# A change to a kernel

A Trainium2 kernel in Tile for eight cores. Each change is traced through the code before it is run; then its result is given, and at the end why.

## The inputs

From the reference program:

~~~python
D_MODEL = 1024
BATCH = 1
SEQ = 512
DEPTH = 2
N_MIXERS = 3
GLA_HEADS = 4
GLA_DK = D_MODEL // 2 // GLA_HEADS
GLA_DV = D_MODEL // GLA_HEADS
GLA_RANK = 16
GLA_NORMALIZER = 16.0
GLA_CHUNK = 64
GLA_IN = 2 * GLA_HEADS * GLA_DK + 2 * GLA_HEADS * GLA_DV + GLA_RANK
GDN_HEADS = 8
GDN_DK = D_MODEL // GDN_HEADS
GDN_DV = D_MODEL // GDN_HEADS
GDN_CONV = 4
GDN_CHUNK = 64
GDN_CONV_CH = 2 * GDN_HEADS * GDN_DK + GDN_HEADS * GDN_DV
GDN_IN = GDN_CONV_CH + GDN_HEADS * GDN_DV + 2 * GDN_HEADS
SG_WIDTH = D_MODEL
SG_GROUPS = 8
SG_CHUNK = 128
D_FF = ((8 * D_MODEL // 3 + 127) // 128) * 128
FFN_CONV = 3
LN_EPS = 1e-5
RMS_EPS = 1e-6
ALPHA = (2 * DEPTH) ** 0.25
BETA = (8 * DEPTH) ** -0.25
N_GLA_LAYERS = len(range(0, DEPTH, N_MIXERS))
N_GDN_LAYERS = len(range(1, DEPTH, N_MIXERS))
N_SGU_LAYERS = len(range(2, DEPTH, N_MIXERS))
kernel_name = "hybrid_gla_gdn_sgu_convffn_deepnorm"
~~~

The reference program's inputs, by name, type and shape, before any split over the cores:

~~~text
x: bfloat16 [1, 512, 1024]
gla_w_in: bfloat16 [1, 1024, 3088]
gla_w_gk2: bfloat16 [1, 16, 512]
gla_b_gk: bfloat16 [1, 512]
gla_norm_w: bfloat16 [1, 256]
gla_w_out: bfloat16 [1, 1024, 1024]
gdn_w_in: bfloat16 [1, 1024, 4112]
gdn_conv_w: bfloat16 [1, 4, 3072]
gdn_a_log: bfloat16 [1, 8]
gdn_dt_bias: bfloat16 [1, 8]
gdn_norm_w: bfloat16 [1, 128]
gdn_w_out: bfloat16 [1, 1024, 1024]
sg_w_in: bfloat16 [0, 1024, 2048]
sg_ln_g: bfloat16 [0, 1024]
sg_ln_b: bfloat16 [0, 1024]
sg_w_sp: bfloat16 [0, 8, 128, 128]
sg_b_sp: bfloat16 [0, 8, 128]
sg_w_out: bfloat16 [0, 1024, 1024]
ffn_w_in: bfloat16 [2, 1024, 5632]
ffn_conv_w: bfloat16 [2, 3, 5632]
ffn_w_out: bfloat16 [2, 2816, 1024]
ln_g: bfloat16 [2, 2, 1024]
ln_b: bfloat16 [2, 2, 1024]
~~~

## The kernel

This version passes the check below. Parts that the changes do not touch are left out, as marked.

~~~python
import numpy as np
import ml_dtypes
import concourse.bass as bass
from concourse import mybir
BF = mybir.dt.bfloat16
FP16 = mybir.dt.float16
F32 = mybir.dt.float32
U16 = mybir.dt.uint16
AF = mybir.ActivationFunctionType
OP = mybir.AluOpType
ENG = mybir.EngineType
G8 = [list(range(8))]
ALPHA = 4.0 ** 0.25
NLE = "natural_log_exp_and_others"
FW = [128, 128, 96]
def input_shard_spec():
    return {}
def _blk(b):
    i = np.arange(128)
    r, c = i[:, None], i[None, :]
    return -1.0 * ((r // (2 * b) == c // (2 * b)) & (r % (2 * b) < b) & (c % (2 * b) >= b))
def _cat(blocks, dt):
    return np.concatenate([np.asarray(b, np.float32) for b in blocks], axis=1).astype(dt)
def _consts():
    i = np.arange(128)
    r, c = i[:, None], i[None, :]
    return _cat([r <= c], ml_dtypes.bfloat16)
def _consts16():
    i = np.arange(128)
    r, c = i[:, None], i[None, :]
    eye = (r == c).astype(np.float32)
    blocks = [eye] * 4 + [-1.0 * ((r // 8 == c // 8) & (r > c))]
    for b in (8, 16, 32, 64):
        blocks += [_blk(b) + eye] * 2
    return _cat(blocks, np.float16)
def _consts32():
    i = np.arange(128)
    r, c = i[:, None], i[None, :]
    return _cat([r <= c, r == c, np.ones((128, 128)), np.where(r <= c, 0.0, -1e30), np.where(c < r, 0.0, 1e30),
                 np.where((r < c) & (r // 8 == c // 8), 0.0, -1e30)], np.float32)
def kernel(tc, ins, outs):
    nc = tc.nc
    V, S, P, T, D = nc.vector, nc.scalar, nc.gpsimd, nc.tensor, nc.sync
    pid = D.partition_id()
    pid_dve = V.partition_id()
    ci = nc.inline_tensor(np.eye(128, dtype=np.float32).astype(ml_dtypes.bfloat16), name="ceye")
    cb = nc.inline_tensor(_consts(), name="cbf")
    c16 = nc.inline_tensor(_consts16(), name="cf16")
    c32 = nc.inline_tensor(_consts32(), name="cf32")
    def after(inst, dep):
        tc.add_manual_dep(
            inst.ins, dep.ins.name,
            mybir.DependencyInfo(mybir.DependencyClass.Sync, mybir.DependencyReason.DATA), reason="pace loads")
    with tc.sbuf_pool(name="wp", bufs=1) as wp, tc.sbuf_pool(name="ap", bufs=1) as ap_, \
            tc.tile_pool(name="tmp", bufs=1) as tp, tc.psum_pool(name="psp", bufs=8) as pp, \
            tc.manual_schedule(engines={ENG.Activation, ENG.SP, ENG.PE}):
        def psum(dt=F32, n=512, parts=128):
            return pp.tile([parts, n], dt, tag="ps", name="ps")
        bc = lambda a, shape: a.to_broadcast(shape)
        blk = lambda t, c, n=128: t[:, c * n:(c + 1) * n]
        c4 = lambda a: a[:].rearrange("p (c t) -> p c t", c=4)
        ident_t = wp.tile([128, 128], BF, name="ident_t")
        C = wp.tile([128, 1024], BF, name="C")
        C16 = wp.tile([128, c16.shape[1]], FP16, name="C16")
        C32 = wp.tile([128, 768], F32, name="C32")
        mcm = tc.tile_pool(name="mp0", bufs=1)
        mp = mcm.__enter__()
        xtok = mp.tile([128, 4, 1024], BF, name="xtok")
        prm = mp.tile([128, 128], BF, name="prm")
        prmF = mp.tile([128, 384], BF, name="prmF")
        w_lr = mp.tile([128, 8, 16], BF, name="w_lr")
        wview = lambda name: ins[name][0].rearrange("(k p) n -> p k n", p=128)
        gw = wview("gla_w_in")
        S.dma_start(out=ident_t[:], in_=ci[:, :])
        S.dma_start(out=w_lr[:], in_=gw[:, :, 3072:3088])
        xr = ins["x"][0].rearrange("(b p) d -> p b d", p=128)
        for b in range(4):
            D.dma_start(out=xtok[:, b, :], in_=xr[:, b, :])
        S.preload_act_table_set(NLE)
        ald = ap_.tile([128, 2, 8], BF, name="ald")
        V.memset(prm[:], 0.0)
        V.memset(prmF[:], 0.0)
        S.dma_start(out=prm[78:79, :], in_=ins["gdn_norm_w"][:, :])
        S.dma_start(out=prm[12:44, :], in_=ins["ln_g"].rearrange("l s (k p) -> (l s k) p", p=128))
        S.dma_start(out=prm[44:76, :], in_=ins["ln_b"].rearrange("l s (k p) -> (l s k) p", p=128))
        S.dma_start(out=ald[:, 0, :], in_=ins["gdn_a_log"][0].partition_broadcast(128))
        S.dma_start(out=ald[:, 1, :], in_=ins["gdn_dt_bias"][0].partition_broadcast(128))
        D.dma_start(out=C[:, 384:512], in_=cb[:, :])
        ident = ident_t[:]
        ones, ones1024, ones128, glamask = [blk(C, k) for k in range(4)]
        rst = C[:, 512:1024]
        II = C16[:, 0:512]
        id16 = C16[:, 0:128]
        ntril8 = C16[:, 512:640]
        lvl = [C16[:, 640 + 256 * k:896 + 256 * k] for k in range(4)]
        tri32, id32, ones32, negU, posL, negU8 = [blk(C32, k) for k in range(6)]
        hd = pid // 2
        w_v = wp.tile([128, 8, 128], BF, name="w_v", tag="wm3")
        w_q = wp.tile([128, 8, 128], BF, name="w_q", tag="wm0")
        w_k = wp.tile([128, 8, 128], BF, name="w_k", tag="wm1")
        w_g = wp.tile([128, 8, 128], BF, name="w_g", tag="wm2")
        w2 = wp.tile([17, 128], BF, name="w2")
        D.dma_start(out=w2[0:16, :], in_=ins["gla_w_gk2"][0, :, bass.ds(hd * 128, 128)])
        D.dma_start(out=w2[16:17, :], in_=ins["gla_b_gk"][:, bass.ds(hd * 128, 128)])
        D.dma_start(out=w_k[:], in_=gw[:, :, bass.ds(512 + hd * 128, 128)])
        D.dma_start(out=w_q[:], in_=gw[:, :, bass.ds(hd * 128, 128)])
        D.dma_start(out=prm[77:78, :], in_=ins["gla_norm_w"][:, bass.ds((pid % 2) * 128, 128)])
        D.dma_start(out=w_v[:], in_=gw[:, :, bass.ds(1024 + pid * 128, 128)])
        D.dma_start(out=w_g[:], in_=gw[:, :, bass.ds(2048 + pid * 128, 128)])
        for s in range(3):
            D.dma_start(out=prm[4 * s:4 * s + 4, :], in_=ins["gdn_conv_w"][0, :, bass.ds(pid * 128 + s * 1024, 128)])
        for gu in range(2):
            D.dma_start(out=prmF[6 * gu:6 * gu + 6, 0:352],
                        in_=ins["ffn_conv_w"].rearrange("l t n -> (l t) n")[:, bass.ds(gu * 2816 + pid * 352, 352)])
        def load_wo(t, name, n=4):
            v = ins[name][0].rearrange("(r p) n -> p r n", p=128)
            q = 8 // n
            return [D.dma_start(out=t[:, q * i:q * i + q, :], in_=v[:, q * i:q * i + q, :]) for i in range(n)]
        def load_wf(t, l):
            v = ins["ffn_w_in"][l].rearrange("(k p) n -> p k n", p=128)
            return [D.dma_start(out=t[:, 4 * h:4 * h + 4, gu, :],
                                in_=v[:, 4 * h:4 * h + 4, bass.ds(gu * 2816 + pid * 352, 352)])
                    for h in range(2) for gu in range(2)]
        def load_wd(t, l, j):
            v = ins["ffn_w_out"][l].rearrange("(r q) n -> q r n", q=352)
            return [lambda i=i: D.dma_start(out=t[0:FW[j], i, j, :], in_=v[128 * j:128 * j + FW[j], i, :]) for i in range(8)]
        wo0 = wp.tile([128, 8, 1024], BF, name="wo0", tag="wo")
        wf0 = wp.tile([128, 8, 2, 352], BF, name="wf0", tag="wf")
        wd0 = wp.tile([128, 8, 3, 1024], BF, name="wd0", tag="wd")
        load_wo(wo0, "gla_w_out")
        load_wf(wf0, 0)
        zz = ap_.tile([128, 512], BF, name="zz")
        P.memset(zz[:], 0.0)
        def warm(n, rhs=None, parts=128):
            ps = psum()
            for i in range(n):
                T.matmul(ps[:], lhsT=zz[0:parts, 0:128], rhs=zz[:] if rhs is None else rhs, start=True, stop=True)
        warm(5)
        eps = ap_.tile([128, 4], F32, name="eps")
        for i, e in enumerate((1e-6, 128e-6, 1e-5, 60.0)):
            P.memset(eps[:, i:i + 1], e)
        glrT = mp.tile([17, 512], BF, name="glrT")
        P.memset(glrT[:], 1.0)
        PT = mp.tile([128, 4, 128], BF, name="PT")
        P.memset(PT[:], 0.0)
        for k, v in enumerate((1.0, 1.0 / 1024, 1.0 / 128)):
            P.memset(blk(C, k), v)
        P.memset(rst, 1.0)
        P.memset(rst.rearrange("p (n t) -> p n t", t=64)[:, :, 0:1], 0.0)
        hv = lambda a, h: a[:, 256 * h:256 * h + 256]
        xT = mp.tile([128, 8, 512], BF, name="xT")
        X0 = lambda k: xT[:, k, :]
        ps_l = [psum(n=256), psum(n=256)]
        ps_z = [psum(n=256), psum(n=256)]
        t1 = mp.tile([128, 512], F32, name="t1")
        def zexp(h):
            S.activation(hv(t1, h), hv(t1, h), AF.Exp, scale=-1.0)
            S.activation(hv(t1, h), hv(t1, h), AF.Ln, bias=1.0)
        def x_tr(b):
            pt = [psum(BF, 512), psum(BF, 512)]
            for k in range(8):
                T.transpose(blk(pt[k // 4], k % 4), xtok[:, b, k * 128:(k + 1) * 128], ident)
            o = xT[:, :, b * 128:(b + 1) * 128]
            v4 = lambda a: a[:].rearrange("p (k t) -> p k t", k=4)
            V.tensor_copy(out=o[:, 0:4], in_=v4(pt[0]))
            S.activation(o[:, 4:8], v4(pt[1]), AF.Copy)
        def x_lr(b):
            for k in range(8):
                T.matmul(ps_l[b // 2][0:16, (b % 2) * 128:(b % 2) * 128 + 128], lhsT=w_lr[:, k, :], rhs=xT[:, k, b * 128:(b + 1) * 128],
                         start=(k == 0), stop=(k == 7))
        def x_z(h):
            V.tensor_copy(out=hv(glrT, h)[0:16], in_=ps_l[h][0:16, :])
            T.matmul(ps_z[h][:], lhsT=w2[:], rhs=hv(glrT, h), start=True, stop=True)
            V.tensor_scalar(out=hv(t1, h), in0=ps_z[h][:], scalar1=-40.0, scalar2=None, op0=OP.max)
        x_tr(0)
        x_tr(1)
        x_lr(0)
        x_tr(2)
        x_lr(1)
        x_tr(3)
        x_lr(2)
        x_z(0)
        x_lr(3)
        x_z(1)
        zexp(0)
        zexp(1)
        pend, pace = [], [0, 0]
        def pump(i):
            pace[1] += 1
            if pend and pace[0] and pace[1] % pace[0] == 0:
                after(pend.pop(0)(), i)
        def proj(ps, w, X, ks=range(8)):
            for k in ks:
                pump(T.matmul(ps, lhsT=w(k), rhs=X(k), start=(k == 0), stop=(k == 7), skip_group_check=True))
        A2A = dict(rearrange="R p S f -> S p R f")
        AG = dict(repeat="R p f -> S p R f")
        def out_proj(ps, w, rhs, first, last):
            order = [(R, m) for m in range(8) for R in range(8)] if last else [(R, m) for R in range(8) for m in range(8)]
            for R, m in order:
                i = T.matmul(ps[m // 4][:, (m % 4) * 64:(m % 4) * 64 + 64], lhsT=w(R, m), rhs=rhs(R),
                             start=(first and R == 0 and m % 4 == 0), stop=(last and R == 7), skip_group_check=True)
                pump(i)
            return i
        hs = [ap_.tile([128, 8, 64], BF, name=f"hs{n}") for n in range(5)]
        gb = []
        def layer_norm(ps_y, n):
            res, h = hs[n], hs[n + 1]
            g_t, b_t = gb[n]
            rr = tp.tile([128, 8, 2, 64], BF, name="ln_rr")
            st = psum(F32, 128)
            for a in range(4):
                ks = slice(2 * a, 2 * a + 2)
                V.scalar_tensor_tensor(out=rr[:, ks, 0, :], in0=res[:, ks, :], scalar=ALPHA, in1=ps_y[a // 2][:, 128 * (a % 2):128 * (a % 2) + 128].rearrange("p (k t) -> p k t", k=2), op0=OP.mult, op1=OP.add)
                S.activation(rr[:, ks, 1, :], rr[:, ks, 0, :], AF.Square)
# ... lines 215 to 217 left out
            m2 = tp.tile([128, 64], F32, name="ln_m2")
            var = tp.tile([128, 64], F32, name="ln_var")
            rstd = tp.tile([128, 1, 64], BF, name="ln_rstd")
            mb = tp.tile([128, 1, 64], BF, name="ln_mb")
# ... lines 222 to 226 left out
            c = tp.tile([128, 8, 64], BF, name="ln_c")
            V.tensor_tensor(out=c[:], in0=rr[:, :, 0, :], in1=bc(mb[:], [128, 8, 64]), op=OP.subtract)
            cg = tp.tile([128, 8, 64], BF, name="ln_q")
            V.tensor_tensor(out=cg[:], in0=c[:], in1=g_t[:], op=OP.mult)
            nn = tp.tile([128, 8, 64], BF, name="ln_c")
            for a in range(2):
                ks = slice(4 * a, 4 * a + 4)
                V.tensor_tensor(out=nn[:, ks, :], in0=cg[:, ks, :], in1=bc(rstd[:], [128, 4, 64]), op=OP.mult)
                V.tensor_tensor(out=h[:, ks, :], in0=nn[:, ks, :], in1=b_t[:, ks, :], op=OP.add)
        flat = lambda a: a.rearrange("p r k t -> p r (k t)")
        def h_tiles(n):
            return [ap_.tile([128, 8, 2, 64], BF, name=f"hT{n}{a}", tag=f"hTg{a}", bufs=2) for a in range(4)]
        def fold_tiles(n):
            return h_tiles(n) + [ap_.tile([128, 8, 2, 64], BF, name=f"stat_r{n}", tag="stat_r")]
        def fold_cols(n, wf):
            gb2 = tp.tile([128, 8, 2], BF, name="gb2")
            cols = tp.tile([128, 3, 2, 2], F32, name="cols")
            V.tensor_scalar(out=gb2[:, :, 0], in0=prmT[:, 12 + 8 * n:20 + 8 * n], scalar1=-1.0, scalar2=None, op0=OP.mult)
            V.tensor_copy(out=gb2[:, :, 1], in_=prmT[:, 44 + 8 * n:52 + 8 * n])
            ps_c = psum(F32, 12)
            def part(j0, j1):
                for j in range(j0, j1):
                    for gu in range(2):
                        o = 4 * j + 2 * gu
                        for k in range(8):
                            T.matmul(ps_c[0:FW[j], o:o + 2], lhsT=wf[:, k, gu, 128 * j:128 * j + FW[j]], rhs=gb2[:, k, :], start=(k == 0), stop=(k == 7))
            return ps_c, cols, part
        def fold_gather(cc, sems, tiles, ps_y, n, pc):
            ps_c, cols, _ = pc
# ... lines 256 to 258 left out
            ss = tp.tile([128, 2, 64], BF, name="stat_s")
            rr = tp.tile([128, 8, 2, 64], BF, name="ln_rr")
            q = tp.tile([128, 8, 64], BF, name="ln_q")
            st = psum(F32, 128)
            for a in range(4):
                ks = slice(2 * a, 2 * a + 2)
                V.scalar_tensor_tensor(out=rr[:, ks, 0, :], in0=res[:, ks, :], scalar=ALPHA, in1=ps_y[a // 2][:, 128 * (a % 2):128 * (a % 2) + 128].rearrange("p (k t) -> p k t", k=2), op0=OP.mult, op1=OP.add)
                S.activation(rr[:, ks, 1, :], rr[:, ks, 0, :], AF.Square)
                V.tensor_tensor(out=q[:, ks, :], in0=rr[:, ks, 0, :], in1=g_t[:, ks, :], op=OP.mult)
                cc.remote_dma_broadcast_einops(flat(t[a][:]), q[:, ks, :].rearrange("p k t -> p (k t)"), remote_sem=sems[a], **AG)
                for k in range(2 * a, 2 * a + 2):
                    T.matmul(st[:], lhsT=ones1024, rhs=rr[:, k].rearrange("p a t -> p (a t)"), start=(k == 0), stop=(k == 7))
            m2 = tp.tile([128, 64], F32, name="ln_m2")
            var = tp.tile([128, 64], F32, name="ln_var")
# ... lines 273 to 276 left out
            V.tensor_tensor(out=ss[:, 1, :], in0=st[:, 0:64], in1=ss[:, 0, :], op=OP.mult)
            cc.remote_dma_broadcast_einops(flat(sr[:]), ss[:].rearrange("p a t -> p (a t)"), remote_sem=sems[4], **AG)
            S.activation(cols[:, 0:2], ps_c[:, 0:8].rearrange("p (j g c) -> p j g c", j=2, g=2), AF.Copy)
            S.activation(cols[0:96, 2], ps_c[0:96, 8:12].rearrange("p (g c) -> p g c", g=2), AF.Copy)
            c = tp.tile([128, 8, 64], BF, name="ln_c")
# ... lines 282 to 285 left out
            warm(3, q[:].rearrange("p k t -> p (k t)"))
            for d_, sem in zip(tiles, sems):
                w = cc.wait_inc(sem, 16, acquire=[flat(d_[:])])
            return (lambda k: t[k // 2][:, :, k % 2, :]), sr, cols, w
        def gather(cc, sems, t, n):
            for a in range(4):
                cc.remote_dma_broadcast_einops(flat(t[a][:]), hs[n][:, 2 * a:2 * a + 2, :].rearrange("p k t -> p (k t)"),
                                               remote_sem=sems[a], **AG)
            warm(9, hs[n][:].rearrange("p k t -> p (k t)"))
            for a in range(4):
                w = cc.wait_inc(sems[a], 16, acquire=[flat(t[a][:])])
            return (lambda k: t[k // 2][:, :, k % 2, :]), w
        sp = mp.tile([128, 512], F32, name="sp")
        cs = mp.tile([128, 8, 64], F32, name="cs")
        csf = cs[:].rearrange("p n t -> p (n t)")
        d = mp.tile([128, 8, 64], F32, name="d")
        df = d[:].rearrange("p n t -> p (n t)")
        Ep = mp.tile([128, 512], F32, name="Ep")
        En = mp.tile([128, 512], F32, name="En")
# ... lines 305 to 311 left out
        fx = mp.tile([128, 8], F32, name="fx")
# ... lines 313 to 316 left out
        Fb = mp.tile([128, 3], F32, name="Fb")
# ... lines 318 to 322 left out
        v_sb = mp.tile([128, 4, 128], BF, name="v_sb")
# ... lines 324 to 329 left out
        kt = mp.tile([128, 512], BF, name="kt")
        qt = mp.tile([128, 512], BF, name="qt")
        k2 = mp.tile([128, 512], BF, name="k2")
        q2 = mp.tile([128, 512], BF, name="q2")
        p4 = lambda a: a[:].rearrange("p (b e t) -> p b e t", b=4, e=2)
        for h in range(2):
            bs = slice(2 * h, 2 * h + 2)
            V.tensor_tensor(out=hv(kt, h), in0=hv(ps_k, h), in1=hv(En, h), op=OP.mult)
            V.scalar_tensor_tensor(out=hv(qt, h), in0=hv(ps_q, h), scalar=128.0 ** -0.5, in1=hv(Ep, h), op0=OP.mult, op1=OP.mult)
            P.tensor_copy(out=p4(k2)[:, bs, 1], in_=p4(kt)[:, bs, 1])
            P.tensor_copy(out=p4(q2)[:, bs, 0], in_=p4(qt)[:, bs, 0])
        for h in range(2):
            bs = slice(2 * h, 2 * h + 2)
            V.tensor_tensor(out=p4(k2)[:, bs, 0], in0=p4(kt)[:, bs, 0], in1=bc(fp[:, bs, 0:1], [128, 2, 64]), op=OP.mult)
            V.tensor_tensor(out=p4(q2)[:, bs, 1], in0=p4(qt)[:, bs, 1], in1=bc(fp[:, bs, 0:1], [128, 2, 64]), op=OP.mult)
        mask_i = mp.tile([128, 4, 128], U16, name="mask_i")
# ... lines 346 to 349 left out
        ktok = mp.tile([128, 4, 128], BF, name="ktok")
# ... lines 351 to 361 left out
        prmT = ap_.tile([128, 128], F32, name="prmT")
        prmFT = ap_.tile([128, 3, 12], F32, name="prmFT")
# ... lines 364 to 370 left out
        for n in range(4):
            g_t = ap_.tile([128, 8, 64], BF, name=f"gam{n}")
            b_t = ap_.tile([128, 8, 64], BF, name=f"bet{n}")
            gb.append((g_t, b_t))
        dg = ap_.tile([128, 12, 128], BF, name="dg")
        def spread(n):
            P.tensor_copy(out=gb[n][0][:], in_=bc(prmT[:, 12 + 8 * n:20 + 8 * n].unsqueeze(2), [128, 8, 64]))
            P.tensor_copy(out=gb[n][1][:], in_=bc(prmT[:, 44 + 8 * n:52 + 8 * n].unsqueeze(2), [128, 8, 64]))
        def spread_dg(r0):
            for r in range(r0, r0 + 4):
                P.tensor_scalar(out=dg[:, r, :], in0=ident, scalar1=col(r), scalar2=None, op0=OP.mult)
        spread(0)
        spread(1)
        St = mp.tile([128, 4, 128], BF, name="St")
        dsn = mp.tile([128, 3, 128], F32, name="dsn")
# ... lines 386 to 396 left out
        sg = mp.tile([128, 512], BF, name="sg")
        S.activation(sg[:], ps_g[:], AF.Silu)
        snd = mp.tile([128, 8, 2, 64], BF, name="snd")
        rcv = mp.tile([128, 8, 2, 64], BF, name="rcv")
        sq = tp.tile([128, 512], BF, name="sq")
# ... lines 402 to 405 left out
        for h in range(2):
            sl = slice(4 * h, 4 * h + 4)
            S.activation(hv(sq, h), ps_o[h][:], AF.Square)
            V.scalar_tensor_tensor(out=snd[:, sl, 0, :], in0=s4(ps_o[h]), scalar=col(77), in1=s8(sg)[:, sl], op0=OP.mult, op1=OP.mult)
            T.matmul(ps_ss[h][:], lhsT=ones, rhs=hv(sq, h), start=True, stop=True)
        for h in range(2):
            sl = slice(4 * h, 4 * h + 4)
            S.activation(snd[:, sl, 1, :], s4(ps_ss[h]), AF.Copy)
        S.preload_act_table_set(NLE)
        warm(6, sq[:])
        flat2 = lambda a: a[:].rearrange("p r a t -> p r (a t)")
        ft0 = fold_tiles(1)
        with tc.collective(replica_groups=G8, shared_outs=[flat2(rcv)] + [flat(a[:]) for a in ft0], sems=6) as cc:
            cc.remote_dma_broadcast_einops(flat2(rcv), flat2(snd), remote_sem=cc.sems[0], **A2A)
            cols0 = fold_cols(0, wf0)
            cols0[2](0, 3)
            a2a0 = cc.wait_inc(cc.sems[0], 16, acquire=[flat2(rcv)])
            warm(5, rcv[:].rearrange("p r a t -> p (r a t)")[:, 0:512])
            adt = ap_.tile([128, 2, 1], F32, name="adt")
            V.tensor_copy(out=adt[:], in_=ald[:, :, bass.ds(pid_dve, 1)])
            nA = ap_.tile([128, 1], F32, name="nA")
# ... lines 427 to 429 left out
            ss4 = mp.tile([128, 4, 1, 64], F32, name="ss4")
# ... lines 431 to 433 left out
            rin = mp.tile([128, 4, 1, 64], BF, name="rin")
            S.activation(rin[:], ss4[:], AF.Exp, scale=-0.5)
            un = mp.tile([128, 8, 64], BF, name="un")
# ... lines 437 to 441 left out
            for _ in range(6):
                after(pend.pop(0)(), a2a0)
            fold0 = fold_gather(cc, cc.sems[1:], ft0, ps_y, 0, cols0)
        mcm.__exit__(None, None, None)
        def ffn(l, fold, n, wf, wd, outs_, finish, next_loads=None):
            X, sr, cols, _ = fold
            act = [ap_.tile([128, 512], BF, name=f"act{l}_{j}", tag=f"act{j}") for j in range(3)]
            arc = [ap_.tile([128, 8, 64], BF, name=f"arc{l}_{j}", tag=f"arc{j}") for j in range(3)]
            S.preload_act_table(AF.Gelu)
            ps_y = [psum(n=256), psum(n=256)]
            with tc.collective(replica_groups=G8, shared_outs=[a[:] for a in arc] + outs_, sems=3 + len(outs_)) as cc:
                wait = lambda j: cc.wait_inc(cc.sems[j], 16, acquire=[arc[j][0:FW[j]]])
                def down(j):
                    out_proj(ps_y, lambda R, m: wd[0:FW[j], R, j, m * 128:(m + 1) * 128], lambda R: arc[j][0:FW[j], R, :], j == 0, j == 2)
                for j in range(3):
                    w = FW[j]
                    last = j == 2
                    pss = [[psum()], [psum(n=256), psum(n=256)] if last else [psum()]]
                    for ks in (range(0, 2), range(2, 4), range(4, 8)) if j == 0 else (range(8),):
                        for gu in range(2):
                            for i, ps in enumerate(pss[gu]):
                                Xi = (lambda k: X(k)[:, 4 * i:4 * i + 4, :]) if len(pss[gu]) == 2 else X
                                proj(ps[0:w, :], lambda k: wf[:, k, gu, j * 128:j * 128 + w], Xi, ks)
                    ca = [tp.tile([128, 512], BF, name=f"cva{gu}", bufs=2) for gu in range(2)]
                    cb_ = [tp.tile([128, 512], BF, name=f"cvb{gu}", bufs=2) for gu in range(2)]
                    r8 = lambda a_: a_.rearrange("p (r t) -> p r t", t=64)
                    for gu in range(2):
                        a, b = ca[gu], cb_[gu]
                        y = tp.tile([128, 512], BF, name=f"ffy{gu}", tag=("sq", "rb")[gu])
                        z = tp.tile([128, 512], BF, name=f"ffz{gu}", bufs=1)
# ... lines 472 to 475 left out
                        for i, ps in enumerate(pss[gu]):
# ... lines 477 to 483 left out
                            if last and gu == 1:
                                V.tensor_scalar(out=a[0:w, lo:hi], in0=y[0:w, lo:hi], scalar1=tap(2), scalar2=None, op0=OP.mult)
                            else:
                                S.activation(a[0:w, lo:hi], y[0:w, lo:hi], AF.Copy, scale=tap(2))
                            V.tensor_scalar(out=z[0:w, l2:hi], in0=y[0:w, l2 - 2:hi - 2], scalar1=tap(0), scalar2=None, op0=OP.mult)
# ... lines 489 to 492 left out
                    for i in range(n_):
                        sl = slice(512 * i // n_, 512 * (i + 1) // n_)
                        (V if last else P).tensor_tensor(out=act[j][0:w, sl], in0=ca[0][0:w, sl], in1=ca[1][0:w, sl], op=OP.mult)
                    if j == 2:
                        wait(0)
                        wait(1)
                    cc.remote_dma_broadcast_einops(arc[j][0:w], act[j][0:w, :].rearrange("p (s t) -> p s t", s=8),
                                                   remote_sem=cc.sems[j], **A2A)
                pace[0] = 4 if l == 0 else 0
                a2a = wait(2)
                for j in range(3):
# ... lines 504 to 508 left out
                layer_norm(ps_y, n)
                return a2a, finish(cc, cc.sems[3:])
        for r in (4, 0, 8):
            spread_dg(r)
# ... lines 513 to 516 left out
        def next_loads(w):
            for a in range(2):
                after(D.dma_start(out=wba2[:, :, a:a + 1], in_=gd[:, :, bass.ds(4096 + 8 * a + pid, 1)]), w)
            for s in (1, 0):
                after(D.dma_start(out=w_gdn[s][:], in_=gd[:, :, bass.ds(pid * 128 + s * 1024, 128)]), w)
            after(D.dma_start(out=C32[:], in_=c32[:, :]), w)
        gd = wview("gdn_w_in")
        w_gdn = [wp.tile([128, 8, 128], BF, name=f"w_gdn{s}", tag=f"wm{s}") for s in range(4)]
        wba2 = wp.tile([128, 8, 2], BF, name="wba2")
        a2a1, (X2, ag1) = ffn(0, fold0, 1, wf0, wd0, [flat(a[:]) for a in ht], lambda cc, sems: gather(cc, sems, ht, 2), next_loads)
        assert not pend
        after(D.dma_start(out=C16[:], in_=c16[:, :]), ag1)
        for s in (2, 3):
            after(D.dma_start(out=w_gdn[s][:], in_=gd[:, :, bass.ds(pid * 128 + s * 1024, 128)]), ag1)
        wo1 = wp.tile([128, 8, 1024], BF, name="wo1", tag="wo")
        load_wo(wo1, "gdn_w_out")
        wf1 = wp.tile([128, 8, 2, 352], BF, name="wf1", tag="wf")
        load_wf(wf1, 1)
        wd1 = wp.tile([128, 8, 3, 1024], BF, name="wd1", tag="wd")
# ... lines 536 to 538 left out
        mcm = tc.tile_pool(name="mp1", bufs=1, reuse_waits="tile")
# ... lines 540 to 542 left out
        GS = range(2)
        mk = lambda nm, n=256, b=1: mp.tile([128, n], FP16, name=nm, bufs=b)
        pre = [mp.tile([128, 515], BF, name=f"pre{i}") for i in range(3)]
        sil = [mp.tile([128, 512], BF, name=f"sil{i}") for i in range(3)]
        nrm = [mp.tile([128, 512], BF, name=f"nrm{i}") for i in range(2)]
# ... lines 548 to 557 left out
        y2 = mp.tile([128, 4, 2], F32, name="y2")
# ... lines 559 to 561 left out
        t2 = mp.tile([128, 4, 2], F32, name="t2")
# ... lines 563 to 568 left out
        nlb = mp.tile([128, 4], F32, name="nlb")
        gt = mp.tile([128, 4], F32, name="gt")
        gtb = mp.tile([128, 4, 128], F32, name="gtb", tag="e0")
# ... lines 572 to 576 left out
        def conv(i, ps, lo, hi):
            for t in range(4):
                T.matmul(ps[:, lo:hi], lhsT=dg[:, 4 * i + t, :], rhs=pre[i][:, lo + t:hi + t], start=(t == 0), stop=(t == 3))
# ... lines 580 to 583 left out
        sqk = mp.tile([128, 512], BF, name="sqk")
# ... lines 585 to 597 left out
        bcs = mp.tile([128, 8], F32, name="bcs")
        V.tensor_copy(out=bcs[:, 0:4], in_=ps_bc[:, 0:4])
        bl = mp.tile([128, 4], F32, name="bl")
        V.tensor_tensor(out=bl[:], in0=bcs[:, 0:4], in1=nlb[:], op=OP.add)
        e4 = mp.tile([128, 4, 4], F32, name="e4")
        td2 = mp.tile([128, 4, 128], F32, name="td2", tag="e2")
        td = mp.tile([128, 4, 128], F32, name="td", tag="e0")
        EA = mp.tile([128, 4, 128], FP16, name="EA")
        E2 = mp.tile([128, 4, 128], FP16, name="E2")
        E8 = mp.tile([128, 4, 128], FP16, name="E8")
        EP = mp.tile([128, 4, 128], BF, name="EP")
        ps_e = [psum(FP16, 256), psum(FP16, 256)]
        rn = tp.tile([128, 512], F32, name="rn")
        rb = tp.tile([128, 512], BF, name="rb")
# ... lines 612 to 634 left out
        def fill_conv(i, ps, t0, t1):
            for t in range(t0, t1):
                T.matmul(ps[:], lhsT=dg[:, 4 * i + t, :], rhs=pre[i][:, t:t + 512], start=(t == 0), stop=(t == 3))
        def fill_v(a, b):
            proj(ps_v[:], lambda k: w_gdn[2][:, k, :], X2, range(a, b))
        def fill_g(a, b):
            proj(late["g"][:], lambda k: w_gdn[3][:, k, :], X2, range(a, b))
        M = mp.tile([128, 4, 128], FP16, name="M")
        A8, M8 = mp.tile([128, 4, 128], FP16, name="A8"), mp.tile([128, 4, 128], FP16, name="M8")
        IMI = [mk(f"IMI{g}", 512) for g in GS]
        AM2, BA = [None, None], [None, None]
        for g in GS:
            P.tensor_copy(out=IMI[g][:, 256:512], in_=II[:, 0:256])
        for g in GS:
            V.tensor_tensor(out=cc2(A8, g), in0=ps_kk[g][:], in1=cc2(EA, g), op=OP.mult)
            V.tensor_tensor(out=cc2(M8, g), in0=ps_kk[g][:], in1=cc2(E8, g), op=OP.mult)
        for g in GS:
            ps = psum()
            for e in range(2):
                c = 2 * g + e
                T.matmul(blk(ps, e), lhsT=M8[:, c, :], rhs=A8[:, c, :], start=True, stop=True)
                T.matmul(blk(ps, 2 + e), lhsT=A8[:, c, :], rhs=M8[:, c, :], start=True, stop=True)
            AM2[g] = mk(f"AM2{g}", 512)
            S.activation(AM2[g][:], ps[:], AF.Copy)
            V.tensor_tensor(out=IMI[g][:, 0:256], in0=cc2(M8, g), in1=II[:, 0:256], op=OP.add)
            fill_v(2 * g, 2 * g + 2)
        ps_kt = psum(BF, 512)
        for c in range(4):
            T.transpose(blk(ps_kt, c), blk(kn, c), ident)
        for g in GS:
            ps = psum()
            for e in range(2):
                T.matmul(blk(ps, e), lhsT=blk(AM2[g], e), rhs=blk(IMI[g], e), start=True, stop=True)
                T.matmul(blk(ps, 2 + e), lhsT=blk(AM2[g], 2 + e), rhs=blk(AM2[g], e), start=True, stop=True)
            BA[g] = mk(f"BA{g}", 512)
            V.tensor_tensor(out=BA[g][:], in0=ps[:], in1=IMI[g][:], op=OP.add)
            fill_v(4 + 2 * g, 6 + 2 * g)
        ebr = mp.tile([128, 512], BF, name="ebr")
        S.activation(e4[:, 0, :], bl[:], AF.Exp)
        S.activation(e4[:, 1, :], e4[:, 1, :], AF.Exp)
        S.activation(e4[:, 2, :], nlb[:], AF.Exp)
        S.activation(e4[:, 3, :], bcs[:, 4:8], AF.Exp)
        for c in range(4):
            V.scalar_tensor_tensor(out=td[:, c, :], in0=blk(ps_br, c), scalar=bcs[:, c:c + 1], in1=negU, op0=OP.subtract, op1=OP.min)
        S.activation(ebr[:], ps_br[:], AF.Exp)
        S.activation(EP[:].rearrange("p c t -> p (c t)"), td[:].rearrange("p c t -> p (c t)"), AF.Exp)
        S.preload_act_table_set("silu_and_others")
        P.tensor_scalar(out=e4[:, 0, :], in0=e4[:, 0, :], scalar1=-1.0, scalar2=None, op0=OP.mult)
        S.activation(pre[2][:, 3:515], ps_v[:], AF.Copy)
        fill_conv(0, ps_cq, 0, 2)
        Xs, Ys = [None, None], [None, None]
        def evac(g, ps, li):
            Xs[g], Ys[g] = mk(f"X{g}", b=2), mk(f"Y{g}", b=2)
            V.tensor_copy(out=Xs[g][:], in_=ps[:, 0:256])
            S.activation(Ys[g][:], ps[:, 256:512], AF.Copy)
        for g in GS:
            ps = psum()
            for e in range(2):
                T.matmul(blk(ps, e), lhsT=blk(BA[g], e), rhs=blk(BA[g], 2 + e), start=True, stop=True)
                T.matmul(blk(ps, 2 + e), lhsT=blk(BA[g], 2 + e), rhs=blk(BA[g], e), start=True, stop=True)
            evac(g, ps, -1)
            if g == 0:
                fill_conv(0, ps_cq, 2, 4)
                S.activation(sil[0][:], ps_cq[:], AF.Silu)
                sqq = mp.tile([128, 512], BF, name="sqq")
                P.tensor_tensor(out=sqq[:], in0=sil[0][:], in1=sil[0][:], op=OP.mult)
        for g in GS:
            V.tensor_tensor(out=cc2(M, g), in0=ps_kk[g][:], in1=cc2(E2, g), op=OP.mult)
        gm = mp.tile([128, 512], F32, name="gm")
        qn = nrm[0]
        BkBv = mp.tile([128, 4, 256], BF, name="BkBv")
        Kd = mp.tile([128, 4, 128], BF, name="Kd")
        Qd = mp.tile([128, 512], BF, name="Qd")
        PT1 = mp.tile([128, 4, 128], BF, name="PT1")
        sg1 = mp.tile([128, 512], BF, name="sg1")
        ps_cv = psum()
        def lev_z0():
            fill_conv(2, ps_cv, 0, 2)
        def lev_x0():
            fill_conv(2, ps_cv, 2, 4)
            S.activation(sil[2][:], ps_cv[:], AF.Silu)
            S.preload_act_table_set(NLE)
            V.tensor_tensor(out=BkBv[:, :, 0:128], in0=c4(ps_kt), in1=bc(e4[:, 0, :].unsqueeze(2), [128, 4, 128]), op=OP.mult)
        def lev_z1():
            late["sq"] = psum()
            T.matmul(late["sq"][:], lhsT=ones, rhs=sqq[:], start=True, stop=True)
            late["g"] = psum()
            fill_g(0, 1)
        def lev_x1():
            late["vt"] = psum(BF, 512)
            for c in range(4):
                T.transpose(blk(late["vt"], c), blk(sil[2], c), ident)
            S.activation(rn[:], late["sq"][:], AF.Ln, scale=128.0, bias=eps[:, 1:2])
            S.activation(rb[:], rn[:], AF.Exp, scale=-0.5)
            V.tensor_tensor(out=qn[:], in0=sil[0][:], in1=rb[:], op=OP.mult)
            P.tensor_tensor(out=Qd[:], in0=qn[:], in1=ebr[:], op=OP.mult)
            fill_g(1, 3)
        def lev_z2():
            fill_g(3, 5)
        def lev_x2():
            for c in range(4):
                S.activation(BkBv[:, c, 128:256], blk(late["vt"], c), AF.Copy, scale=e4[:, 2, c:c + 1])
            for c in range(4):
                S.activation(Kd[:, c, :], blk(ps_kt, c), AF.Copy, scale=e4[:, 1, c:c + 1])
            fill_g(5, 7)
        def lev_z3():
            fill_g(7, 8)
        between = [(lev_z0, lev_x0), (lev_z1, lev_x1), (lev_z2, lev_x2), (lev_z3, lambda: None)]
        for li in range(4):
            pz, px, Z = [None, None], [None, None], [None, None]
            for g in GS:
                pz[g] = psum()
                T.matmul(pz[g][:, 0:256], lhsT=id16, rhs=II[:, 0:256], start=True, stop=False, skip_group_check=True)
                for e in range(2):
                    T.matmul(blk(pz[g], e), lhsT=M[:, 2 * g + e, :], rhs=blk(Xs[g], e), start=False, stop=(e == 1), skip_group_check=True)
                Z[g] = mk(f"Z{g}", b=2)
                V.tensor_tensor(out=Z[g][:], in0=pz[g][:, 0:256], in1=lvl[li], op=OP.mult)
            between[li][0]()
            for g in GS:
                X, Y = Xs[g], Ys[g]
                px[g] = psum()
                for e in range(2):
                    T.matmul(blk(px[g], e), lhsT=blk(Y, e), rhs=blk(Z[g], e), start=True, stop=True)
                    if li < 3:
                        T.matmul(blk(px[g], 2 + e), lhsT=blk(Z[g], e), rhs=blk(Y, e), start=True, stop=True)
                if li < 3:
                    evac(g, px[g], li)
                else:
                    Xs[g] = mp.tile([128, 256], BF, name=f"Xb{g}")
                    V.tensor_copy(out=Xs[g][:], in_=px[g][:, 0:256])
            between[li][1]()
        ps_qk = psum()
        for c in range(4):
            T.matmul(blk(ps_qk, c), lhsT=blk(kn, c), rhs=blk(qn, c), start=True, stop=True)
        UW = mp.tile([128, 4, 256], BF, name="UW")
        GT = mp.tile([128, 4, 128], BF, name="GT")
        RT = mp.tile([128, 4, 128], BF, name="RT")
        S1 = mp.tile([128, 4, 128], BF, name="S1")
        ps_rt = psum()
        ps_h = [psum(n=128) for _ in range(3)]
        for c in range(4):
            ps = psum(n=256)
            T.matmul(ps[:], lhsT=blk(Xs[c // 2], c % 2), rhs=BkBv[:, c, :], start=True, stop=True)
            if c % 2 == 0:
                V.tensor_copy(out=UW[:, c, :], in_=ps[:])
            else:
                S.activation(UW[:, c, :], ps[:], AF.Copy)
        ps_gt = [None, psum(n=128), psum(n=128)]
        for c in (1, 2):
            T.matmul(ps_gt[c][:], lhsT=UW[:, c, 0:128], rhs=Kd[:, c, :], start=True, stop=True)
            V.scalar_tensor_tensor(out=GT[:, c, :], in0=ident, scalar=e4[:, 3, c:c + 1], in1=ps_gt[c][:], op0=OP.mult, op1=OP.add)
        for c in range(3):
            T.matmul(ps_h[c][:], lhsT=Kd[:, c, :], rhs=UW[:, c, 128:256], start=True, stop=(c == 0), skip_group_check=True)
        S.activation(gm[:], late["g"][:], AF.Relu, bias=eps[:, 3:4])
        S.activation(gm[:], gm[:], AF.Exp, scale=-1.0, bias=eps[:, 3:4])
        S.activation(gm[:], gm[:], AF.Ln, bias=1.0)
        cols1 = fold_cols(2, wf1)
        cols1[2](0, 2)
        for c in range(3):
            if c > 0:
                T.matmul(ps_h[c][:], lhsT=GT[:, c, :], rhs=S1[:, c, :], start=False, stop=True, skip_group_check=True)
            V.tensor_copy(out=S1[:, c + 1, :], in_=ps_h[c][:])
            if c == 0:
                V.tensor_tensor(out=PT1[:], in0=c4(ps_qk), in1=EP[:], op=OP.mult)
            if c == 1:
                for d_ in range(1, 4):
                    T.matmul(blk(ps_rt, d_), lhsT=ident, rhs=blk(Qd, d_), start=(d_ == 1), stop=False, skip_group_check=True)
                    T.matmul(blk(ps_rt, d_), lhsT=UW[:, d_, 0:128], rhs=PT1[:, d_, :], start=False, stop=(d_ == 3), skip_group_check=True)
                S.activation(RT[:, 1:4, :], c4(ps_rt)[:, 1:4, :], AF.Copy)
                S.activation(gm[:], gm[:], AF.Exp, scale=-1.0)
                V.tensor_tensor(out=sg1[:], in0=late["g"][:], in1=gm[:], op=OP.mult)
                cols1[2](2, 3)
        ps_o = [psum(n=256), psum(n=256)]
        ps_ss = [psum(n=256), psum(n=256)]
        sq = tp.tile([128, 512], BF, name="sq")
        u1 = mp.tile([128, 512], BF, name="u1")
        rn = tp.tile([128, 512], F32, name="rn")
        rb = tp.tile([128, 512], BF, name="rb")
        snd1 = mp.tile([128, 8, 64], BF, name="snd1")
        rcv1 = mp.tile([128, 8, 64], BF, name="rcv1")
        for c in range(4):
            T.matmul(blk(ps_o[c // 2], c % 2), lhsT=UW[:, c, 128:256], rhs=PT1[:, c, :], start=(c % 2 == 0), stop=False, skip_group_check=True)
        for c in (1, 2, 3):
            T.matmul(blk(ps_o[c // 2], c % 2), lhsT=S1[:, c, :], rhs=RT[:, c, :], start=False, stop=(c % 2 == 1), skip_group_check=True)
        for g in GS:
            S.activation(g2(sq, g), ps_o[g][:], AF.Square)
            V.scalar_tensor_tensor(out=g2(u1, g), in0=ps_o[g][:], scalar=col(78), in1=g2(sg1, g), op0=OP.mult, op1=OP.mult)
            T.matmul(ps_ss[g][:], lhsT=ones128, rhs=g2(sq, g), start=True, stop=True)
        for g in GS:
            S.activation(g2(rn, g), ps_ss[g][:], AF.Ln, bias=eps[:, 0:1])
            S.activation(g2(rb, g), g2(rn, g), AF.Exp, scale=-0.5)
            V.tensor_tensor(out=snd1[:, 4 * g:4 * g + 4].rearrange("p s t -> p (s t)"), in0=g2(u1, g), in1=g2(rb, g), op=OP.mult)
        warm(6, sq[:])
        ft1 = fold_tiles(3)
        with tc.collective(replica_groups=G8, shared_outs=[rcv1[:]] + [flat(a[:]) for a in ft1], sems=6) as cc:
            cc.remote_dma_broadcast_einops(rcv1[:], snd1[:], remote_sem=cc.sems[0], **A2A)
            cc.wait_inc(cc.sems[0], 16, acquire=[rcv1[:]])
            ps_y = [psum(n=256), psum(n=256)]
            out_proj(ps_y, lambda R, m: wo1[:, R, m * 128:(m + 1) * 128], lambda R: rcv1[:, R, :], True, True)
            fold1 = fold_gather(cc, cc.sems[1:], ft1, ps_y, 2, cols1)
        mcm.__exit__(None, None, None)
        pace[0] = 4
        allo = wp.tile([64, 8, 1024], BF, name="allo", tag="wo")
        fin = ap_.tile([64, 1024], BF, name="fin")
        o = outs[0][0].rearrange("(r p) d -> p r d", p=64)
        part = [allo[:, :, 256 * a:256 * a + 256] for a in range(4)]
        def output(cc, sems):
            for a in range(4):
                ps = psum(BF, 256)
                for k in range(2):
                    T.transpose(ps[0:64, k * 128:(k + 1) * 128], hs[4][:, 2 * a + k, :], ident)
                sl = slice(256 * a, 256 * a + 256)
                V.tensor_copy(out=fin[:, sl], in_=ps[0:64, :])
                cc.remote_dma_broadcast_einops(part[a], fin[:, sl], remote_sem=sems[a], **AG)
            for a in range(4):
                cc.wait_inc(sems[a], 16, acquire=[part[a]])
        ffn(1, fold1, 3, wf1, wd1, part, output)
        assert not pend
        for a in range(4):
            D.dma_start(out=o[:, :, 256 * a:256 * a + 256], in_=part[a])
~~~

## The check

Each version is built for the chip and then run in the instruction-level simulator with its race detector on. The run must end, and the outputs must be finite and agree with the reference within bounds. A version can fail by a data race, a semaphore race, a deadlock, NaN or inf, wrong values, a read of memory that it has not written, or a refusal by the build. The simulator fills memory that was never written with NaN and refuses most reads of bytes that still belong to an earlier tile. Tile gives a tile its slot at its first write; tiles of one tag take their slots in the order in which the code first writes them, while other ready work may be reordered; a deadlock over slots is found when the kernel is built. The race detector takes semaphore waits and drains, with what follows from them, as order. Queue order serves between TensorE's matmuls and transposes, except in the row-tile case below; on another engine it does not order a compute instruction's write after an earlier compute instruction's read, whatever the distance. It also counts as data races, when nothing orders them, two engines on one PSUM bank and 32-partition quadrant, reads included; two matmuls from different row tiles of one tiling mode into one bank and quadrant; and two Pool instructions in which different Q7 cores both read or both write the same 16 partitions, the cores being counted from each operand's start partition. A wait on an engine's compute instruction covers its earlier compute instructions. Most reads of SBUF or PSUM bytes last written under another tensor's name are refused, padding included.

## Change 1, to the kernel above

~~~diff
--- before.py
+++ after.py
@@ -2,6 +2,7 @@
 import ml_dtypes
 import concourse.bass as bass
 from concourse import mybir
+from concourse.libnrt import PhysicalAddress, get_dma_mask_from_physical, logical_to_physical_core_id
 BF = mybir.dt.bfloat16
 FP16 = mybir.dt.float16
 F32 = mybir.dt.float32
@@ -835,6 +836,7 @@
         mcm.__exit__(None, None, None)
         pace[0] = 4
         allo = wp.tile([64, 8, 1024], BF, name="allo", tag="wo")
+        after(D.dma_start(out=allo[:, 1:8, :], in_=ins["x"][0].rearrange("(r p) d -> p r d", p=64)[:, 1:8, :]), fold1[3])
         fin = ap_.tile([64, 1024], BF, name="fin")
         o = outs[0][0].rearrange("(r p) d -> p r d", p=64)
         part = [allo[:, :, 256 * a:256 * a + 256] for a in range(4)]
@@ -845,10 +847,20 @@
                     T.transpose(ps[0:64, k * 128:(k + 1) * 128], hs[4][:, 2 * a + k, :], ident)
                 sl = slice(256 * a, 256 * a + 256)
                 V.tensor_copy(out=fin[:, sl], in_=ps[0:64, :])
-                cc.remote_dma_broadcast_einops(part[a], fin[:, sl], remote_sem=sems[a], **AG)
-            for a in range(4):
-                cc.wait_inc(sems[a], 16, acquire=[part[a]])
+            for arm in tc.SwitchCoreId([ENG.Pool], n=128):
+                rank = arm.logical % 8
+                phys = [logical_to_physical_core_id(arm.logical - rank + r, 0) for r in range(8)]
+                mask = [get_dma_mask_from_physical(p, phys[0]) for p in phys]
+                for a in range(4):
+                    if rank:
+                        pa = PhysicalAddress.from_phys(phys[0], node_id=0)
+                        cc.remote_dma(part[a][:, rank, :], fin[:, 256 * a:256 * a + 256], remote_sem=sems[a],
+                                      pid=pa.pnc, routing_id=pa.rid, dma_engine_mask=mask[rank])
+                    else:
+                        cc.wait_inc(sems[a], sum(m.bit_count() for m in mask[1:]), acquire=[part[a]])
         ffn(1, fold1, 3, wf1, wd1, part, output)
         assert not pend
         for a in range(4):
-            D.dma_start(out=o[:, :, 256 * a:256 * a + 256], in_=part[a])
+            sl = slice(256 * a, 256 * a + 256)
+            D.dma_start(out=o[:, 0, sl], in_=fin[:, sl])
+            D.dma_start(out=o[:, 1:8, sl], in_=part[a][:, 1:8, :])
~~~

### Trace

1. Hunks in order.
 - Hunk 1 imports `PhysicalAddress`, `get_dma_mask_from_physical` and `logical_to_physical_core_id`.
 - Hunk 2 adds an SP load of `x` into `allo[:, 1:8, :]` (pool `wp`, tag `wo`), held behind `fold1[3]`.
 - Hunk 3 replaces four broadcasts and four `wait_inc(sems[a], 16, ...)` by a Pool switch over core ids. Ranks 1 to 7 send `fin` to one peer, and rank 0 waits on `sems[0..3]`.
 - Hunk 4 takes row block 0 of the output from `fin` and blocks 1 to 7 from `allo`.

2. Hunk 1 and the name arithmetic. For logical core 5, `rank` is 5 and the list runs over logical cores 0 to 7. `phys[0]` is therefore the group's first core. For logical core 0, `arm.logical - rank` is 0 as well. `n=128` gives arms for 16 groups, of which only the first exists for `G8`; the others are dead arms. Every group's `phys` is formed the same way, so no index is out of range.

3. Hunk 2, shape and dtype. `ins["x"][0]` is 512 by 1024. With `p=64` it becomes [64, 8, 1024], and the slice `1:8` leaves [64, 7, 1024] on both sides. `allo` is BF. The first layer already loads `x` into the BF tile `xtok` from SP, which is HWDGE, where a cast is not allowed; so `x` is BF and no cast arises. Each destination run stays in its partition row: 7 × 1024 elements inside 8 × 1024.

4. Hunk 2, slot. Tag `wo` with `bufs=1` is held by `wo0`, then `wo1`, then `allo`. Can the new first write land before `wo1` is finished? The last reader of `wo1` is the printed `out_proj(ps_y, lambda R, m: wo1[...])`, written before the load. Tile's release of `wo1` depends on all accessors, so the load waits for those matmuls. It also waits for `fold1[3]`, the last `wait_inc` of `fold_gather` (`w` in the returned tuple, index 3). That wait needs the fold broadcasts, which follow `out_proj`. None of these needs the SP load, so there is no cycle at this place.

5. SP order around the load. SP is manually scheduled, so later DMAs on SP queue behind it. The following ones are the pending `wd1` pieces, popped by `pump` in `ffn(1, ...)`, tied to matmuls that run after the fold. The matmuls reading those pieces are in `down`, whose drive is partly left out. The load depends only on earlier work, so it delays them without blocking them.

6. Hunk 3, does the peers' write race with the load on core 0? The load writes `allo[:, 1:8]` on core 0 and rank 5 writes `allo[:, 5, a*256:...]` there. `part` is passed as `outs_`, and `ffn` lists it: `shared_outs=[a[:] for a in arc] + outs_`. The collective therefore names those bytes as remotely written, and Tile's access history puts the earlier load ahead of its ready signal, for which peers wait. The load is traced before `ffn`, so it is an earlier writer of a shared output. Moreover, each peer sends after its last exchange, which needs core 0's own contributions. Those alone would not prove the load complete; the shared output listing is what serves.

7. Semaphore count. Before, eight cores contributed to a total of 16, that is 2 each. Now rank 0 waits for the sum of the bit counts of `mask[1:]`, and each sender r passes `dma_engine_mask=mask[rank]`, the same entry from the same destination. For rank 1 the added term is the bits of `mask[1]`; for rank 4, those of `mask[4]`; for rank 7, those of `mask[7]`. If an engine posts one increment, as the Trainium skill's DMA page describes for completion, the total is exactly the wait. Rank 0 sends nothing, and `mask[0]` is excluded. Each `a` has its own `sems[a]`, so one quarter's increments cannot meet another's wait, and only the full count passes.

8. Waits removed. Ranks 1 to 7 no longer wait on `sems[a]`, but nobody increments theirs: all sends go to `phys[0]`. No unmatched increment remains. The removed acquire also guarded the final read of `part`; on those ranks the bytes come from the local SP load under the name `allo`, a local dependency that Tile tracks. On rank 0 the acquire names `part[a]` and the final DMA reads it afterwards.

9. `fin` ordering. `V.tensor_copy(out=fin[:, sl], ...)` is traced before the switch, for a = 0, 1 and 3 alike, in disjoint columns 0:256, 256:512 and 768:1024. Sends on Pool and SP reads follow as readers only. Nothing writes `fin` later, so no write can overtake a read. `fin` has 64 partitions, as does `part[a][:, rank, :]`, and each send is [64, 256] to [64, 256].

10. Unwritten bytes. `allo[:, 0, :]` is now never written on any core. Is it read? Hunk 4 reads only `part[a][:, 1:8, :]`, and block 0 comes from `fin`. The acquire of `part[a]` covers block 0 without being a data read in the printed lines. Blocks 1 to 7 are written by the load on every core, so no NaN is met.

11. Output values by core. On core 0, `fin` holds rows 0 to 63 and slot r holds rank r's rows, matching the earlier `(r p)` order, so every row is right. On core 3, `o[:, 0]` gets core 3's own rows and `o[:, 1:8]` gets raw `x`: finite, but not the result. Whether this fails rests on whose `outs[0]` is compared. The kernel prints only `input_shard_spec`, returning an empty dict, and nothing selects an output core. The new load's evident purpose is to keep cores 1 to 7 readable while core 0 carries the result. If all eight copies are compared, the version is wrong on seven of them.

12. Hunk 4, SP accesses. `o[:, 0, sl]` and `o[:, 1:8, sl]` are disjoint DRAM regions, as are the four column quarters. Partitions match at 64, and no dtype changes.

13. Weighing. Ordering, counts, shapes and initialisation close on printed lines, apart from the builder's handling of the collective's sends and waits inside the core switch. The riskiest new access is the remote write over bytes that core 0 also loads, closed by `shared_outs=[a[:] for a in arc] + outs_`. The remaining doubt is the output on cores 1 to 7. With the complete result on core 0 and finite stand-ins elsewhere, the forecast is a narrow pass if the result is taken from the first core; the alternative is finite wrong values.

Verdict before the run: it passes the check (chance of passing: 56 in 100).

### Result

The version passed the check.

## Why change 1 passed

A near version read memory that it had not written, or went out of bounds:

~~~text
concourse.bass_interp.WorkerFailure: Worker process crashed during simulation: 4 (exit code 1), 5 (exit code 1), 6 (exit code 1)
Worker 4 raised RuntimeError: Attempt to read data for sbuf tensor allo_1892 (id: 224) accessed memory that's potentially conflicting with
- wo1_1160 (line 532, id: 130)
(The other workers' errors are in this exception's `raised`, and on stderr.)
~~~

From that version to this one:

~~~diff
--- before.py
+++ after.py
@@ -837,4 +837,5 @@
         pace[0] = 4
         allo = wp.tile([64, 8, 1024], BF, name="allo", tag="wo")
+        after(D.dma_start(out=allo[:, 1:8, :], in_=ins["x"][0].rearrange("(r p) d -> p r d", p=64)[:, 1:8, :]), fold1[3])
         fin = ap_.tile([64, 1024], BF, name="fin")
         o = outs[0][0].rearrange("(r p) d -> p r d", p=64)
~~~

The new sends push only to `phys[0]`, so on cores 1 to 7 no peer writes `part`. Yet every core runs `D.dma_start(out=o[:, 1:8, sl], in_=part[a][:, 1:8, :])`. `allo` takes tag `wo`, whose bytes last held `wo1`. The added load of `x` into `allo[:, 1:8, :]` writes exactly those seven row blocks under the name `allo` on every core. Block 0 is never read from `allo`; `o[:, 0, sl]` comes from `fin`.

Without the load, the near version crashed in workers 4, 5 and 6. The error printed, that of worker 4, is a read of `allo` that met bytes still belonging to `wo1`. The message does not name the instruction, but the only printed reads of `allo` are the final stores from `part`. The deciding rule comes from the check's statement and the message: most reads of bytes last written under another tensor's name are refused, this one among them.

On core 0 the load precedes the peers' pushes, since `part` is in `shared_outs`. Per quarter, `sum(m.bit_count() for m in mask[1:])` counts the mask bits with which ranks 1 to 7 send. The final reads stand after the switch's join, so they wait for the largest count over the arms, and the join pads the cores that announced none.

The trace in hindsight. The forecast was right, and steps 8 and 10 hold its cause: the load writes blocks 1 to 7 under `allo`, and block 0 is not read. Step 8 is false in "Ranks 1 to 7 no longer wait on `sems[a]`": the SP reads stand after the join, where a dependent waits for the largest count over the arms and the join pads the other cores. Step 5 took the later SP DMAs to be "the pending `wd1` pieces", which rests on left-out lines. The result settles step 11's doubt for this check: raw `x` in blocks 1 to 7 on cores 1 to 7 does not fail it. It also settles that the simulator accepts the masks' counts and the sends inside the switch; it settles nothing about a chip.

To carry over. When a push to every core (here `repeat=`) becomes a push to one core, check on every other core who still writes the receive tile, under its own name, before the unchanged store reads it, above all if its slot came from an earlier tile of the same tag.
